# A change to a kernel

A Trainium2 kernel in raw Bass. Each change is traced through the code before it is run; then its result is given, and at the end why.

## The inputs

From the reference program:

~~~python
D_MODEL = 2048
BATCH = 1
SEQ = 256
DEPTH = 1
CHUNK = 64
Q_BLOCK = 128
ROPE_THETA = 500000.0
ROPE_FRACTION = 4
NORM_EPS = 1e-6
ATTN_HEAD_DIM = 128
ATTN_WIDTH = D_MODEL // 2
ATTN_HEADS = ATTN_WIDTH // ATTN_HEAD_DIM
ATTN_KV_HEADS = max(1, ATTN_HEADS // 4)
KV_WIDTH = ATTN_KV_HEADS * ATTN_HEAD_DIM
IDX_HEADS = 8
IDX_HEAD_DIM = 64
TOPK_MAX = 256
RWKV_HEAD_DIM = 64
RWKV_WIDTH = D_MODEL - ATTN_WIDTH
RWKV_HEADS = RWKV_WIDTH // RWKV_HEAD_DIM
DECAY_LORA = 64
ICLR_LORA = 64
GATE_LORA = 64
GN_EPS = 64e-5
MIX_WIDTH = ATTN_WIDTH + RWKV_WIDTH
D_FF = 5632
PROJ_SPLITS = (ATTN_WIDTH, KV_WIDTH, KV_WIDTH,
               IDX_HEADS * IDX_HEAD_DIM, IDX_HEAD_DIM, IDX_HEADS,
               RWKV_WIDTH, RWKV_WIDTH, RWKV_WIDTH,
               DECAY_LORA, ICLR_LORA, GATE_LORA)
PROJ_WIDTH = sum(PROJ_SPLITS)
kernel_name = 'hymba_dsa_rwkv7_macaron_block'
~~~

The reference program's inputs, by name, type and shape:

~~~text
x: float32 [1, 256, 2048]
ffn1_norm: float32 [1, 2048]
ffn1_w_gate: float32 [1, 2048, 5632]
ffn1_w_up: float32 [1, 2048, 5632]
ffn1_w_down: float32 [1, 5632, 2048]
mix_norm: float32 [1, 2048]
w_in: float32 [1, 2048, 5384]
w_out: float32 [1, 2048, 2048]
rwkv_mu_r: float32 [1, 1024]
rwkv_mu_k: float32 [1, 1024]
rwkv_mu_v: float32 [1, 1024]
rwkv_mu_w: float32 [1, 64]
rwkv_mu_a: float32 [1, 64]
rwkv_mu_g: float32 [1, 64]
rwkv_w0: float32 [1, 1024]
rwkv_w2: float32 [1, 64, 1024]
rwkv_a0: float32 [1, 1024]
rwkv_a2: float32 [1, 64, 1024]
rwkv_g2: float32 [1, 64, 1024]
rwkv_k_k: float32 [1, 1024]
rwkv_k_a: float32 [1, 1024]
rwkv_r_k: float32 [1, 16, 64]
rwkv_gn_gain: float32 [1, 1024]
rwkv_gn_bias: float32 [1, 1024]
ffn2_norm: float32 [1, 2048]
ffn2_w_gate: float32 [1, 2048, 5632]
ffn2_w_up: float32 [1, 2048, 5632]
ffn2_w_down: float32 [1, 5632, 2048]
final_norm: float32 [2048]
~~~

## The kernel

This version passes the check below. Parts that the changes do not touch are left out, as marked.

~~~python
from contextlib import ExitStack
import numpy as np
import concourse.bass as bass
from concourse import mybir
F32 = mybir.dt.float32
F32R = mybir.dt.float32r
ALU = mybir.AluOpType
ACT = mybir.ActivationFunctionType
AX = mybir.AxisListType
P = 128
D = 2048
S = 256
TB = S // P
F = 5632
COLS = 512
KD = D // P
# ... lines 17 to 19 left out
RW = 1024
NT = RW // P
SLOTS = 4
KT = 2
GD = KD // KT
GF = KF // KT
FC = F // COLS
DC = D // COLS
MIX_GROUPS = 11 * GD + DC * GD
AH = 8
KVW = 256
ATT_SCALE = float(P) ** -0.5
IDX_HEADS = 8
IDX_SCALE = (IDX_HEADS ** -0.5) * (64 ** -0.5)
TOPK = 64
TAKEN = -float(2.0 ** 127)
HIDDEN = -float(2.0 ** 126)
OFF = -1e30
RH = 16
C = 64
NCHUNK = S // C
# ... lines 41 to 69 left out
def build(nc, a, out):
    with ExitStack() as ctx:
# ... lines 72 to 81 left out
        raw = sb("raw", [P, SLOTS, KT, COLS])
        whi = sb("whi", [P, SLOTS, KT, COLS], F32R)
        wlo = sb("wlo", [P, SLOTS, KT, COLS], F32R)
        xh = sb("xh", [P, KD, S], F32R)
        xl = sb("xl", [P, KD, S], F32R)
        consts = sb("consts", [P, CONST_WIDTH])
        ident = consts[:, 0:128]
# ... lines 89 to 100 left out
        stage = sb("stage", [P, 2, TB, COLS])
        silu, act = stage[:, 0], stage[:, 1]
        fgain = stage[:, :, :, :].rearrange("p a b c -> p (a b c)")
        UNIT = NT * S * 4
        arena = sb("arena", [P, 11 * UNIT // 4])
        def at(name, shape, where, unit=0, plus=0, dt=F32):
            return nc.alloc_sbuf_tensor_at(name, shape, dt, offset=address[where.name] + unit * UNIT + plus)
        KB = 1024
        xs = at("xs", [P, TB, D], arena)
        hh = at("hh", [P, KF, S], arena, dt=F32R)
        hl = at("hl", [P, KF, S], arena, plus=KF * S * 4, dt=F32R)
        ar = at("ar", [P, 2, NT, S], arena, 0)
        kk, r = ar[:, 0, :, :], ar[:, 1, :, :]
        k, v = at("k", [P, NT, S], arena, 2), at("v", [P, NT, S], arena, 3)
        temp = at("temp", [P, 5, S], arena, 7)
        qk = at("qk", [P, 10, S], arena, plus=61 * KB)
        vals = at("vals", [P, TB, S], arena, plus=71 * KB)
        qi = at("qi", [P, 5, S], arena, plus=73 * KB)
        lora = at("lora", [P, 2, S], arena, plus=78 * KB)
# ... lines 120 to 131 stand in the diff
        lsum = at("lsum", [P, NT, S], arena, 5)
        pinv = at("pinv", [P, NT, S], arena, 5)
        bonus = at("bonus", [P, NT, S], arena, 5)
        iclr = at("iclr", [P, NT, S], arena, 6)
        gate = at("gate", [P, NT, S], xh, 1)
        hstat = at("hstat", [P, 3, S], stage, plus=4 * KB)
        ka1 = sb("ka1", [P, NT])
        pend = sb("pend", [P, NT * NCHUNK, 1])
        a_tok = at("a_tok", [P, TB, RW], arena, 3)
        v_tok = at("v_tok", [P, TB, RW], arena, 4)
        b_tok = at("b_tok", [P, TB, RW], arena, 0)
        k_tok = at("k_tok", [P, TB, RW], arena, 6)
        bx = at("bx", [P, 2 * RH, 2, C], whi)
        kx = at("kx", [P, 2 * RH, 2, C], wlo)
# ... lines 146 to 162 stand in the diff
        psB = pb("psB", [P, TB, COLS])
        psT = pb("psT", [P, 2 * COLS])
        psM = pb("psM", [P, 2 * COLS])
        pA, pB = (ps[:, :, :].rearrange("p b c -> p (b c)") for ps in (psA, psB))
        pT, pM = psT[:, :], psM[:, :]
        PER = 2 * GD
        m0 = FC * PER + DC * GF
        raw_landed = [sem(f"raw_landed{i}") for i in range(SLOTS)]
        hi_ready = sem("hi_ready")
# ... lines 172 to 196 left out
        round_full = sem("round_full")
# ... lines 198 to 204 left out
        def load_group(sp, src, base, n, per, j, ncol=COLS):
            g = base + j
            slot = g % SLOTS
            if not (isinstance(n, int) and g + n * per < SLOTS):
                sp.wait_ge(hi_ready, n * per + g - SLOTS + 1)
                sp.wait_ge(lo_ready, n * per + g - SLOTS + 1)
            sp.dma_start(raw[:, slot, :, 0:ncol], src).then_inc(raw_landed[slot], 16)
        def split_hi(base, n, per, j, ncol=COLS):
# ... lines 213 to 218 left out
            nc.scalar.copy(whi[:, slot, :, 0:ncol], raw[:, slot, :, 0:ncol]).then_inc(hi_ready, 1)
        def split_lo(base, n, per, j, ncol=COLS):
# ... lines 221 to 225 left out
            nc.vector.tensor_tensor(wlo[:, slot, :, 0:ncol], raw[:, slot, :, 0:ncol],
                                    whi[:, slot, :, 0:ncol].bitcast(F32), ALU.subtract).then_inc(lo_ready, 1)
        def wait_group(base, n, per, j):
            nc.tensor.wait_ge(lo_ready, n * per + base + j + 1)
        def project_tokens(ps, h, l, base, n, per, j, k0, first, last, ncol=COLS):
            wait_group(base, n, per, j)
            slot = (base + j) % SLOTS
            for t in range(KT):
                for tb in range(TB):
                    tok = slice(tb * P, tb * P + P)
# ... lines 236 to 242 left out
        def norm_act(f):
            if f == 0:
                nc.scalar.wait_ge(x_landed, 16)
            else:
                nc.scalar.wait_ge(x_added, DC * f)
            nc.scalar.activation(xs[:, 0, :], x[:, 0, :], ACT.Square, accum_out=ss[:, 0:1]).then_inc(square_ready, 1)
            nc.scalar.wait_ge(norm_step, 2 * f + 1)
            nc.scalar.activation(ss[:, 4:6], ss[:, 2:4], ACT.Sqrt).then_inc(root_ready, 1)
        def norm_dve(f):
            if f == 0:
                nc.vector.wait_ge(x_landed, 16)
            else:
                nc.vector.wait_ge(x_added, DC * f)
# ... lines 256 to 261 left out
            nc.vector.reciprocal(ss[:, 6:8], ss[:, 4:6]).then_inc(norm_step, 1)
# ... lines 263 to 267 left out
        def turn_norm(f):
            for q in range(KD // QK):
                nc.tensor.wait_ge(xs_ready, TB * (f + 1))
# ... lines 271 to 290 left out
        def norm_lo(f):
            for q in range(KD // QK):
                nc.vector.wait_ge(xh_ready, (KD // QK) * f + q + 1)
                ps = (psT, psM)[q % 2]
                for t in range(QK):
                    k = q * QK + t
                    g = f * KD + k
                    mm = nc.vector.scalar_tensor_tensor(xl[:, k, :], ps[:, t * S:t * S + S], pcol[:, g:g + 1],
# ... lines 299 to 434 left out
        def mix_load(sp):
            for j in range(GD):
                g = m0 + j
                slot = g % SLOTS
                sp.wait_ge(hi_ready, g - SLOTS + 1)
                sp.wait_ge(lo_ready, g - SLOTS + 1)
# ... lines 441 to 444 left out
            sp.wait_ge(x_added, DC)
            sp.dma_start(lora_w[0:64, :], a["rwkv_w2"]).then_inc(lora_landed, 16)
            sp.dma_start(lora_w[64:P, :], a["rwkv_a2"]).then_inc(lora_landed, 16)
            sp.dma_start(lora_g[0:64, :], a["rwkv_g2"]).then_inc(lora_landed, 16)
# ... lines 449 to 451 left out
        def out_load(sp, g0, g1):
            for g in range(g0, g1):
                c, j = g // GD, g % GD
                load_group(sp, rows(a["w_out"], j * KT)[:, :, c * COLS:(c + 1) * COLS], w0_out, 0, 0, g)
# ... lines 456 to 464 left out
        def project_small_tokens(ps, at, step, col, width, base, j, k0, first, last):
            slot = (base + j) % SLOTS
            for t in range(KT):
                for tb in range(TB):
                    tok = slice(tb * P, tb * P + P)
# ... lines 470 to 502 left out
        def tiles(ps):
            return ps[:, :].rearrange("p (t s) -> p t s", s=S)
        def in_out(c):
            nc.scalar.wait_ge(group_used, m0 + (c + 1) * GD)
            ps = (pA, pB)[c % 2]
            if c == 0:
# ... lines 509 to 511 left out
                last = nc.scalar.activation(widx[:, :, :], pA[:, 2 * S:2 * S + TB * IDX_HEADS]
                                            .rearrange("p (b h) -> p b h", b=TB), ACT.Copy, scale=IDX_SCALE)
            elif c < 7:
                half = 4 * ((c - 1) % 2)
                if c == 5:
                    full(nc.scalar, "bonus", 1)
                last = nc.scalar.copy((k, r, v)[(c - 1) // 2][:, half:half + 4, :], tiles(ps))
            elif c == 7:
                nc.scalar.copy(qk[:, 8:10, :], tiles(pB)[:, 0:2, :])
                last = nc.scalar.copy(vals[:, :, :], tiles(pB)[:, 2:4, :])
            elif c == 8:
                last = nc.scalar.copy(qi[:, 0:4, :], tiles(ps))
            else:
                last = nc.scalar.copy(qk[:, 4 * (c - 9):4 * (c - 8), :], tiles(ps))
            last.then_inc(in_read, 1)
# ... lines 527 to 544 stand in the diff
            if before[name, i]:
                nc.tensor.wait_ge(round_read[pair[name, i]], before[name, i])
            return PAIRS[pair[name, i]]
        def filled(mm):
            mm.then_inc(round_full, 1)
        def full(eng, name, i):
            eng.wait_ge(round_full, number[name, i] + 1)
            return PAIRS[pair[name, i]]
        def read(ins, name, i):
            ins.then_inc(round_read[pair[name, i]], 1)
        def stored(eng, name, i):
            eng.wait_ge(round_read[pair[name, i]], before[name, i] + 1)
        steps = {name: sem("done_" + name) for name in (
            "qi_roped", "q_roped", "score0_7", "max0", "max1", "exp0", "exp1", "prob0", "prob1",
            "att_hi0", "att_hi1", "lora_wa", "lora_g", "tanh", "gsig", "v1", "kk_sq", "kk_root", "kk_inv",
# ... lines 560 to 562 left out
        vector_step = sem("vector_step")
# ... lines 564 to 570 left out
        def need(eng, name):
            eng.wait_ge(steps[name], 1)
# ... lines 573 to 577 left out
        V, A, T = nc.vector, nc.scalar, nc.tensor
        def tt(out, a0, a1, op):
            return V.tensor_tensor(out, a0, a1, op)
        def vdone(ins, name):
            done(ins, name)
            after(name)
        def vread(ins, name, i):
            read(ins, name, i)
            stored(nc.vector, name, i)
        def adone(ins, name):
            done(ins, name)
            nc.scalar.wait_ge(steps[name], 1)
        def aread(ins, name, i):
            read(ins, name, i)
            stored(nc.scalar, name, i)
        def head_rows(h):
            return slice(64 * (h % 2), 64 * (h % 2) + 64)
        def rope(arr, swap_buf, cosv, sinv, rows_, nt, mask, tag):
            vdone(V.stream_shuffle(swap_buf, arr, mask), tag + "_swapped")
            cb = cosv.unsqueeze(1).to_broadcast([rows_, nt, S])
            sb_ = sinv.unsqueeze(1).to_broadcast([rows_, nt, S])
# ... lines 599 to 662 stand in the diff
            for i in range(2):
                ps = fill("idx", 2 * tb + i)
                for m in range(4):
                    h = 4 * i + m
                    at = (2 * (h % 2) + (h % 4) // 2) * S
# ... lines 668 to 701 stand in the diff
        def cols(name):
            c = 3 * KD + NT * _CHANNELS.index("rwkv_" + name)
            return pcol[:, c:c + NT]
        def chunks(arr):
            return arr[:, :, :].rearrange("p t (c s) -> p (t c) s", s=C)
        def lerp(arr, t0, n, tag, mus, rows_=P):
            part = arr[0:rows_, t0:t0 + n, :]
            diff = temp[0:rows_, 0:n, :]
            tt(diff[:, :, 1:S], part[:, :, 0:S - 1], part[:, :, 1:S], ALU.subtract)
            vdone(V.tensor_scalar(diff[:, :, 0:1], part[:, :, 0:1], -1.0, None, ALU.mult), tag + "_d")
            for t in range(n):
                last = V.scalar_tensor_tensor(part[:, t, :], diff[:, t, :], mus(t0 + t), part[:, t, :],
                                              ALU.mult, ALU.add)
            vdone(last, tag)
        def win_dve():
# ... lines 717 to 729 left out
            for t in range(NT):
                last = V.tensor_tensor_scan(lsum[:, t, :], keep, sw[:, t, :], 0.0, ALU.mult, ALU.add)
# ... lines 732 to 736 left out
            for t in range(NT):
                last = V.tensor_scalar(kk[:, t, :], k[:, t, :], col("k_k", t), None, ALU.mult)
# ... lines 739 to 751 left out
            for t in range(NT):
                last = V.tensor_scalar(ksq[:, t, :], iclr[:, t, :], col("k_a", t), ka1[:, t:t + 1],
# ... lines 754 to 763 left out
            for t in range(NT):
                last = V.scalar_tensor_tensor(ksq[:, t, :], r[:, t, :], col("r_k", t), k[:, t, :],
# ... lines 766 to 776 left out
            tt(a_dec[:, :, 1:C], a_dec[:, :, 1:C], chunks(pdec)[:, :, 0:C - 1], ALU.mult).then_inc(a_rest, 1)
# ... lines 778 to 805 left out
        def rope_heads(arr, swap_buf, tag):
            rope(arr, swap_buf, cos_q, sin_q, 32, arr.shape[1], [16 + i for i in range(16)] + list(range(16)), tag)
        def win_act():
# ... lines 809 to 813 left out
            def sigmoids(name, dst, bias, i):
                ps = full(A, name, i)
                for t in range(4):
                    last = A.activation(dst[:, 4 * i + t, :], tiles(ps)[:, t, :], ACT.Sigmoid,
                                        bias=col(bias, 4 * i + t))
# ... lines 819 to 844 left out
            for i in range(2):
                copy_tokens("at", a_tok, i)
            splits(78, NCH * GD)
            in_out(NCH - 1)
        def copy_tokens(name, dst, i):
            ps = full(A, name, i)
            aread(A.copy(dst[:, i, :], ps[:, :]), name, i)
        def rwkv_systems():
            for name, dst in (("bx", bx), ("kx", kx)):
                for i in range(4):
                    ps = full(V, name, i)
                    vread(tt(dst[:, 8 * i:8 * i + 8, :, :].rearrange("p j a t -> p j (a t)"),
                            ps[:, :].rearrange("p (j a) -> p j a", j=8),
                            mask2.unsqueeze(1).to_broadcast([P, 8, 2 * C]), ALU.mult), name, i)
# ... lines 859 to 871 stand in the diff
            for q in range(31):
                if q:
                    V.wait_ge(substituted, q)
                shape = [P, 31 - q, q + 1]
                tmp = subst[:, 0:(31 - q) * (q + 1)].rearrange("p (t s) -> p t s", s=q + 1)
                tt(tmp, nv[:, q, q + 1:32].unsqueeze(2).to_broadcast(shape),
                   tv[:, q, 0:q + 1].unsqueeze(1).to_broadcast(shape), ALU.mult).then_inc(multiplied, 1)
# ... lines 879 to 897 stand in the diff
                half, blk = c % 2, c // 2
                hp = slice(64 * half, 64 * half + 64)
                if c:
                    ps = full(V, "sa", c)
# ... lines 902 to 907 stand in the diff
                        vdone(tt(sdec[:, :, :], state[:, :, :], pend[:, c:32:4, :].to_broadcast([P, NT, C]),
                                ALU.mult), f"sdec{c}")
                    ps = full(V, "st", c)
                    s3 = ps[:, 0:COLS].rearrange("p (t v) -> p t v", v=C)
                    if c:
                        step = tt(state[:, :, :], sdec[:, :, :], s3, ALU.add)
                    else:
                        step = V.tensor_copy(state[:, :, :], s3)
                    vread(step, "st", c)
                if c:
                    need(V, f"y_intra{c}")
# ... lines 919 to 924 stand in the diff
                vread(V.scalar_tensor_tensor(yi, tiles(ps), -1.0 / C, yi, ALU.mult, ALU.add), "mean", i)
# ... lines 926 to 931 stand in the diff
            vdone(V.reciprocal(hstat[0:RH, 2, :], hstat[0:RH, 1, :]), "gn_inv")
            for i in range(2):
                ps = full(V, "vb", i)
                vread(tt(y[:, 4 * i:4 * i + 4, :], y[:, 4 * i:4 * i + 4, :], tiles(ps), ALU.mult), "vb", i)
            for i in range(2):
                stored(V, "vb", i)
            for t in range(NT):
                last = V.tensor_scalar(y[:, t, :], y[:, t, :], col("gn_gain", t), col("gn_bias", t),
                                       ALU.mult, ALU.add)
            vdone(last, "y_affine")
            for i in range(2):
                stored(V, "bonus", i)
            vdone(tt(y[:, :, :], y[:, :, :], bonus[:, :, :], ALU.add), "y_bonus")
            for i in range(2):
                stored(V, "g", i)
            vdone(tt(y[:, :, :], y[:, :, :], gate[:, :, :], ALU.mult), "y_gated")
            need(V, "mix_hi")
            vdone(tt(xl[:, NT:2 * NT, :], y[:, :, :], xh[:, NT:2 * NT, :].bitcast(F32), ALU.subtract), "mix_lo")
# ... lines 950 to 969 stand in the diff
                              ps[:, COLS:2 * COLS].rearrange("p (t s) -> p t s", s=C))
                if c:
# ... lines 972 to 977 stand in the diff
            adone(A.copy(xh[:, NT:2 * NT, :], y[:, :, :]), "mix_hi")
        def channel_rounds(name, lhs, rhs, width=S):
            for i in range(2):
                ps = fill(name, i)
                for t in range(4):
                    mm = T.matmul(ps[:, t * S:(t + 1) * S], lhs(4 * i + t), rhs, start=True, stop=True)
                filled(mm)
        def spread(name):
            for i in range(2):
                ps = fill(name, i)
                for t in range(4):
                    mm = T.matmul(ps[:, t * S:(t + 1) * S], to_channels[0:RH, 4 * i + t, :], hstat[0:RH, 2, :],
                                  start=True, stop=True)
                filled(mm)
        def head_sums(name, src):
# ... lines 993 to 1033 left out
        def systems_pe():
            T.wait_ge(in_read, NCH)
            for name, arr in (("bx", iclr), ("kx", k)):
                for i in range(4):
                    blk, par = i // 2, i % 2
                    hs = slice(64 * par, 64 * par + 64)
                    ps = fill(name, i)
                    for t in range(NT):
                        for half in range(2):
                            c = 2 * blk + half
                            mm = T.matmul(ps[64 * half:64 * half + 64, t * 2 * C:(t + 1) * 2 * C].rearrange(
                                              "p (a s) -> p a s", a=2),
                                          arr[hs, t, c * C:(c + 1) * C],
                                          ar[hs, :, t, c * C:(c + 1) * C],
# ... lines 1048 to 1058 stand in the diff
                stored(T, "vt", i)
            for i in range(4):
                stored(T, "kx", i)
            def by_chunk(name, lhs, rhs, extra=None):
                for blk in range(2):
                    ps = fill(name, blk)
                    for jj in range(RH):
                        for half in range(2):
                            hs = slice(64 * half, 64 * half + 64)
                            mm = T.matmul(ps[hs, jj * C:(jj + 1) * C], lhs(hs, blk, jj), rhs(hs, blk, jj),
                                          start=True, stop=True)
                    filled(mm)
            def hcol(jj):
                h = 2 * (jj % NT) + jj // NT
                return slice(h * C, h * C + C)
# ... lines 1074 to 1090 left out
            for i in range(2):
                stored(T, "m2", i)
                stored(T, "akv", i)
                stored(T, "at", i)
            by_chunk("sa0", lambda hs, b, jj: tt_all[hs, b * RH + jj, :], lambda hs, b, jj: akv[hs, b, jj * C:(jj + 1) * C])
            for blk in range(2):
                ps = fill("gt", blk)
                for half in range(2):
                    hs = slice(64 * half, 64 * half + 64)
                    for jj in range(RH):
                        par, t = jj // NT, jj % NT
                        mm = T.matmul(ps[64 * par:64 * par + 64, half * COLS + t * C:half * COLS + (t + 1) * C],
                                      a_tok[hs, blk, hcol(jj)], tt_all[hs, blk * RH + jj, :], start=True, stop=True)
                filled(mm)
            for i in range(2):
                stored(T, "gt", i)
# ... lines 1107 to 1112 stand in the diff
                if c:
                    stored(T, "st", c - 1)
                    ps = fill("sa", c)
                    for jj in range(RH):
                        par, t = jj // NT, jj % NT
                        ch = slice(64 * par, 64 * par + 64)
                        mm = T.matmul(ps[hs, jj * C:(jj + 1) * C],
                                      gt[ch, blk, half * COLS + t * C:half * COLS + (t + 1) * C], state[ch, t, :],
                                      start=True, stop=True)
                    filled(mm)
                ps = fill("ys", c)
                if c:
                    for jj in range(RH):
# ... lines 1126 to 1132 left out
                for jj in range(RH):
                    par, t = jj // NT, jj % NT
                    ch = slice(64 * par, 64 * par + 64)
                    out_ = ps[ch, COLS + t * C:COLS + (t + 1) * C]
                    j = blk * RH + jj
                    T.matmul(out_, sa[hs, jj * C:(jj + 1) * C], bx[hs, j, 1, :], start=True, stop=False)
                    mm = T.matmul(out_, v_tok[hs, blk, hcol(jj)], kx[hs, j, 1, :], start=False, stop=True)
                filled(mm)
                if c < NCHUNK - 1:
                    ps = fill("st", c)
                    for jj in range(RH):
                        par, t = jj // NT, jj % NT
                        ch = slice(64 * par, 64 * par + 64)
                        out_ = ps[ch, t * C:(t + 1) * C]
# ... lines 1147 to 1155 stand in the diff
            spread("vb")
        def mix_sp_dmas(eng):
            for i in range(4):
                stored(eng, "bx", i)
            for q in range(4):
                half = q % 2
                eng.dma_start(n_dram[q].rearrange("j s t -> s j t"),
# ... lines 1163 to 1170 stand in the diff
            eng.dma_start(t_dram[1].rearrange("q j s t -> (q j) (s t)"), tinv[:, :]).then_inc(inv_stored, 16)
            eng.wait_ge(inv_stored, 32)
            for q in range(4):
                half = q % 2
                eng.dma_start(tt_all[32 * q:32 * q + 32, :, 32 * half:32 * half + 32],
                              t_dram[0, q].rearrange("j s t -> s j t")).then_inc(inv_landed, 16)
                if half == 0:
                    eng.dma_start(t_plain[32 * q:32 * q + 32, :, :],
                                  t_dram[1, q].rearrange("j t s -> t j s")).then_inc(inv_landed, 16)
        def out_pe():
            need(T, "mix_lo")
            for i in range(TB):
                stored(T, "pv", i)
            for c in range(DC):
                if c >= 2:
                    T.wait_ge(x_added, DC + c - 1)
# ... lines 1187 to 1189 left out
        def out_act():
            for g in range(DC * GD):
                split_hi(w0_out, 0, 0, g)
        def out_dve():
            def add(c):
                V.wait_ge(group_used, w0_out + (c + 1) * GD)
                xc = x[:, :, c * COLS:(c + 1) * COLS]
                tt(xc, (psA, psB)[c % 2][:, :, :], xc, ALU.add).then_inc(x_added, 1)
            for g in range(DC * GD):
                split_lo(w0_out, 0, 0, g)
                if g > GD and g % GD == SLOTS - 1:
                    add(g // GD - 1)
            add(DC - 1)
# ... lines 1203 to 1209 stand in the diff
            norm_act(1)
# ... lines 1211 to 1217 stand in the diff
            for j in range(SLOTS):
                split_lo(m0, 0, 0, j, SMALL)
            norm_dve(1)
# ... lines 1221 to 1234 stand in the diff
        ffn1, ffn2 = a["ffn1"], a["ffn2"]
        base2 = FFN_GROUPS + MIX_GROUPS
        block = ctx.enter_context(nc.Block())
        @block.sync
        def _(sp):
            xv = a["x"].rearrange("(b p) d -> p b d", p=P)
            sp.dma_start(x[:, :, :], xv).then_inc(x_landed, 16)
            sp.dma_start(consts[:, :], a["consts"]).then_inc(const_landed, 16)
            n = 0
            for name in ("ffn1_norm", "mix_norm", "ffn2_norm"):
                sp.dma_start(prow[n:n + KD, :], a[name].rearrange("(k p) -> k p", p=P)).then_inc(const_landed, 16)
                n += KD
            for name in _CHANNELS:
                sp.dma_start(prow[n:n + NT, :], a[name].rearrange("(k p) -> k p", p=P)).then_inc(const_landed, 16)
# ... lines 1249 to 1255 left out
            sp.wait_ge(x_added, (3) * DC)
            sp.dma_start(fgain[:, :], a["final_norm"].rearrange("(o d) -> o d", o=1).to_broadcast([P, D]))\
                .then_inc(gain_landed, 16)
            sp.wait_ge(out_ready, TB)
            sp.dma_start(out.rearrange("(b p) d -> p b d", p=P), xs[:, :, :]).then_inc(out_stored, 16)
            sp.wait_ge(out_stored, 16)
        @block.scalar
        def _(act_engine):
# ... lines 1264 to 1276 left out
        def _(dve):
# ... lines 1278 to 1293 left out
            dve.wait_ge(xs_ready, TB * (4))
# ... lines 1295 to 1297 left out
        def _(pe):
            pe.wait_ge(const_landed, 16 * (8 + len(_CHANNELS)))
            nc.tensor.transpose(psM[:, 0:P], prow[:, :], ident)
            nc.tensor.transpose(psM[:, P:P + 2], prow2[:, :], ident[0:2, 0:2]).then_inc(params_turned, 1)
# ... lines 1302 to 1332 left out
~~~

## The check

Each version is built for the chip and then run in the instruction-level simulator with its race detector on. The run must end, and the outputs must be finite and agree with the reference within bounds. A version can fail by a data race, a semaphore race, a deadlock, NaN or inf, wrong values, a read of memory that it has not written, or a refusal by the build. The simulator fills memory that was never written with NaN and refuses most reads of bytes that still belong to an earlier tile. The race detector takes semaphore waits and drains, with what follows from them, as order. Queue order serves between TensorE's matmuls and transposes, except in the row-tile case below; on another engine it does not order a compute instruction's write after an earlier compute instruction's read, whatever the distance. It also counts as data races, when nothing orders them, two engines on one PSUM bank and 32-partition quadrant, reads included; two matmuls from different row tiles of one tiling mode into one bank and quadrant; and two Pool instructions in which different Q7 cores both read or both write the same 16 partitions, the cores being counted from each operand's start partition. A wait on an engine's compute instruction covers its earlier compute instructions. Most reads of SBUF or PSUM bytes last written under another tensor's name are refused, padding included.

## Change 1, to the kernel above

~~~diff
--- before.py
+++ after.py
@@ -120,12 +120,13 @@
         lora_w = at("lora_w", [P, RW], arena, plus=80 * KB)
         lora_g = at("lora_g", [P, RW], arena, plus=84 * KB)
         widx = sb("widx", [P, TB, IDX_HEADS])
-        att = at("att", [P, AH, S], raw, 0)
-        relu = at("relu", [P, IDX_HEADS, S], raw, 1)
+        att = (at("att0", [P, AH, P], raw, 1, 4 * KB), at("att1", [P, AH, S], raw, 0))
+        turned = at("turned", [P, AH, S], raw, 0)
+        relu = (at("relu0", [P, IDX_HEADS, P], stage, 0), at("relu1", [P, IDX_HEADS, S], raw, 0))
         prob_t = at("prob_t", [P, TB, AH, P], xl, 1)
         score = at("score", [P, TB, S], arena, 7)
         top8 = at("top8", [P, 8], arena, 7, 2 * KB)
-        top = at("top", [P, 3 * AH], arena, 7, 2 * KB + 64)
+        top = [at(f"top{i}", [P, 3 * AH], arena, 7, 2 * KB + 64 + 96 * i) for i in range(TB)]
         ksq = at("ksq", [P, NT, S], arena, 3)
         sw = at("sw", [P, NT, S], arena, 4)
         pdec = at("pdec", [P, NT, S], arena, 4)
@@ -146,17 +147,17 @@
         tt_all = at("tt_all", [P, 2 * RH, C], arena, 2)
         nsys = at("nsys", [P, 1024], arena, 10)
         tinv = at("tinv", [P, 1024], arena, 10, 4 * KB)
-        subst = at("subst", [P, 1024], arena, 8)
-        t_plain = at("t_plain", [P, 2 * RH, 32], arena, 8, 4 * KB)
-        xm = at("xm", [P, 2 * RH, 32], arena, 9)
-        sa = at("sa", [P, RW], arena, 9, 4 * KB)
-        akv = at("akv", [P, TB, RW], arena, 7)
-        sa0 = at("sa0", [P, TB, RW], xl, 1)
-        gt = at("gt", [P, TB, RW], stage)
+        subst = at("subst", [P, 1024], stage, 0, 4 * KB)
+        t_plain = at("t_plain", [P, 2 * RH, 32], raw, 1)
+        xm = at("xm", [P, 2 * RH, 32], arena, 9, KB)
+        akv = at("akv", [P, TB, RW], xl, 1)
+        sa0 = at("sa0", [P, TB, RW], stage)
+        gt = at("gt", [P, TB, RW], arena, 3)
         state = at("state", [P, NT, C], arena, 10)
         sdec = at("sdec", [P, NT, C], arena, 10, 2 * KB)
-        y = at("y", [P, NT, S], arena, 7)
-        ysq = at("ysq", [P, NT, S], arena, 8)
+        sa = at("sa", [P, RW], arena, 10, 4 * KB)
+        y = at("y", [P, NT, S], arena, 2)
+        ysq = at("ysq", [P, NT, S], arena, 3)
         n_dram = nc.dram_tensor("n_dram", [4, 2 * RH, 32, 32], F32, kind="Internal").ap()
         t_dram = nc.dram_tensor("t_dram", [2, 4, 2 * RH, 32, 32], F32, kind="Internal").ap()
         psA = pb("psA", [P, TB, COLS])
@@ -527,18 +528,18 @@
         PAIRS = (pA, pB, pT, pM)
         early = [("z", 0), ("z", 1), ("za", 0), ("za", 1), ("kn", 0), ("kb", 0), ("kb", 1), ("bonus", 0), ("bonus", 1),
                  ("vt", 0), ("vt", 1), ("at", 0), ("at", 1)]
-        names = [("bx", i) for i in range(4)] + [("kx", i) for i in range(4)]
-        names += [("idx", 0), ("idx", 1), ("bt", 0), ("bt", 1), ("kt", 0), ("kt", 1), ("g", 0), ("g", 1),
-                  ("idx", 2), ("idx", 3), ("qk", 0), ("pt", 0), ("pv", 0),
-                  ("qk", 1), ("qk", 2), ("pt", 1), ("pt", 2), ("pv", 1)]
-        names += [("akv", 0), ("akv", 1), ("m1", 0), ("m1", 1), ("m2", 0), ("m2", 1), ("sa0", 0), ("sa0", 1),
-                  ("gt", 0), ("gt", 1)]
-        for c in range(NCHUNK):
-            names += [("sa", c)] * (c > 0) + [("ys", c)] + [("st", c)] * (c < NCHUNK - 1)
-        names += [("mean", 0), ("mean", 1), ("var", 0), ("vb", 0), ("vb", 1)]
-        number = {name: n for n, name in enumerate(early + names)}
+        by_turns = [("bx", i) for i in range(4)] + [("kx", i) for i in range(4)]
+        by_turns += [("idx", 0), ("idx", 1), ("g", 0), ("g", 1), ("bt", 0), ("bt", 1), ("kt", 0), ("kt", 1),
+                     ("idx", 2), ("idx", 3), ("akv", 0), ("akv", 1), ("m1", 0), ("m1", 1), ("m2", 0), ("m2", 1),
+                     ("sa0", 0), ("sa0", 1), ("gt", 0), ("gt", 1)]
+        late = [("qk", 0, 0), ("qk", 1, 1), ("ys", 0, 2), ("st", 0, 3), ("qk", 2, 0),
+                ("sa", 1, 2), ("ys", 1, 3), ("st", 1, 2), ("pt", 0, 1), ("sa", 2, 3), ("ys", 2, 2), ("st", 2, 3),
+                ("pv", 0, 0), ("sa", 3, 2), ("ys", 3, 3), ("pt", 1, 1), ("pt", 2, 0),
+                ("mean", 0, 2), ("mean", 1, 3), ("pv", 1, 1), ("var", 0, 2), ("vb", 0, 0), ("vb", 1, 3)]
+        number = {name: n for n, name in enumerate(early + by_turns + [(name, i) for name, i, _ in late])}
         pair = {name: 2 + n % 2 for n, name in enumerate(early)}
-        pair.update({name: n % 4 for n, name in enumerate(names)})
+        pair.update({name: n % 4 for n, name in enumerate(by_turns)})
+        pair.update({(name, i): p for name, i, p in late})
         before = {name: sum(pair[other] == pair[name] and number[other] < number[name] for other in number)
                   for name in number}
         def fill(name, i):
@@ -599,64 +600,69 @@
             vdone(tt(swap_buf, swap_buf, sb_, ALU.mult), tag + "_sin")
             vdone(tt(arr, arr, cb, ALU.mult), tag + "_cos")
             vdone(tt(arr, arr, swap_buf, ALU.add), tag + "_roped")
-        def attention_dve():
-            for tb in range(TB):
-                nk = (tb + 1) * P
-                sc = score[:, tb, 0:nk]
-                for i in range(2):
-                    stored(V, "idx", 2 * tb + i)
-                for h in range(IDX_HEADS):
-                    src = relu[:, 4 * (h // 4) + 2 * (h % 2) + (h % 4) // 2, 0:nk]
-                    if h == 0:
-                        step = V.tensor_scalar(sc, src, widx[:, tb, 0:1], None, ALU.mult)
-                    else:
-                        step = V.scalar_tensor_tensor(sc, src, widx[:, tb, h:h + 1], sc, ALU.mult, ALU.add)
-                    vdone(step, f"score{tb}_{h}")
-                vdone(V.memset(score[0:64, tb, nk - 64:nk], HIDDEN), f"hidden{tb}")
-                for i in range(TOPK // 8):
-                    vdone(V.max(top8[:, :], sc), f"top{tb}_{i}")
-                    vdone(V.match_replace(sc, top8[:, :], sc, TAKEN), f"taken{tb}_{i}")
-                vdone(V.tensor_scalar(sc, sc, TAKEN, OFF, ALU.not_equal, ALU.mult), f"bias{tb}")
-                for i in range(1 + tb):
-                    hs = AH // (1 + tb)
-                    ps = full(V, "qk", tb + i)
-                    vread(V.scalar_tensor_tensor(att[:, i * hs:(i + 1) * hs, 0:nk],
-                                                ps[:, 0:hs * nk].rearrange("p (h k) -> p h k", k=nk), ATT_SCALE,
-                                                sc.unsqueeze(1).to_broadcast([P, hs, nk]), ALU.mult, ALU.add),
-                         "qk", tb + i)
-                vdone(V.tensor_reduce(top[:, 0:AH], att[:, :, 0:nk], AX.X, ALU.max, negate=True), f"max{tb}")
-                need(V, f"exp{tb}")
-                vdone(V.reciprocal(top[:, 2 * AH:3 * AH], top[:, AH:2 * AH]), f"recip{tb}")
-                vdone(tt(att[:, :, 0:nk], att[:, :, 0:nk],
-                        top[:, 2 * AH:3 * AH].unsqueeze(2).to_broadcast([P, AH, nk]), ALU.mult), f"prob{tb}")
-                need(V, f"att_hi{tb}")
-                ps = PAIRS[pair["pv", tb]]
-                vread(tt(xl[:, 0:AH, tb * P:tb * P + P], ps[:, :].rearrange("p (h q) -> p h q", q=P),
-                        xh[:, 0:AH, tb * P:tb * P + P].bitcast(F32), ALU.subtract), "pv", tb)
+        def scores_dve(tb):
+            nk = (tb + 1) * P
+            sc = score[:, tb, 0:nk]
+            for i in range(2):
+                stored(V, "idx", 2 * tb + i)
+            for h in range(IDX_HEADS):
+                src = relu[tb][:, 4 * (h // 4) + 2 * (h % 2) + (h % 4) // 2, 0:nk]
+                if h == 0:
+                    step = V.tensor_scalar(sc, src, widx[:, tb, 0:1], None, ALU.mult)
+                else:
+                    step = V.scalar_tensor_tensor(sc, src, widx[:, tb, h:h + 1], sc, ALU.mult, ALU.add)
+                vdone(step, f"score{tb}_{h}")
+            vdone(V.memset(score[0:64, tb, nk - 64:nk], HIDDEN), f"hidden{tb}")
+            for i in range(TOPK // 8):
+                vdone(V.max(top8[:, :], sc), f"top{tb}_{i}")
+                vdone(V.match_replace(sc, top8[:, :], sc, TAKEN), f"taken{tb}_{i}")
+            vdone(V.tensor_scalar(sc, sc, TAKEN, OFF, ALU.not_equal, ALU.mult), f"bias{tb}")
+        def logits_dve(tb):
+            nk = (tb + 1) * P
+            hs = AH // (1 + tb)
+            for i in range(1 + tb):
+                ps = full(V, "qk", tb + i)
+                vread(V.scalar_tensor_tensor(att[tb][:, i * hs:(i + 1) * hs, 0:nk],
+                                             ps[:, 0:hs * nk].rearrange("p (h k) -> p h k", k=nk), ATT_SCALE,
+                                             score[:, tb, 0:nk].unsqueeze(1).to_broadcast([P, hs, nk]),
+                                             ALU.mult, ALU.add), "qk", tb + i)
+            vdone(V.tensor_reduce(top[tb][:, 0:AH], att[tb][:, :, 0:nk], AX.X, ALU.max, negate=True), f"max{tb}")
+        def probabilities_dve(tb):
+            nk = (tb + 1) * P
+            need(V, f"exp{tb}")
+            vdone(V.reciprocal(top[tb][:, 2 * AH:3 * AH], top[tb][:, AH:2 * AH]), f"recip{tb}")
+            vdone(tt(att[tb][:, :, 0:nk], att[tb][:, :, 0:nk],
+                     top[tb][:, 2 * AH:3 * AH].unsqueeze(2).to_broadcast([P, AH, nk]), ALU.mult), f"prob{tb}")
+        def attended_lo(tb):
+            need(V, f"att_hi{tb}")
+            ps = PAIRS[pair["pv", tb]]
+            vread(tt(xl[:, 0:AH, tb * P:tb * P + P], ps[:, :].rearrange("p (h q) -> p h q", q=P),
+                     xh[:, 0:AH, tb * P:tb * P + P].bitcast(F32), ALU.subtract), "pv", tb)
         def index_act(tb):
             nk = (tb + 1) * P
             for i in range(2):
                 ps = full(A, "idx", 2 * tb + i)
                 if tb:
-                    need(A, f"score{tb - 1}_{IDX_HEADS - 1}")
-                aread(A.activation(relu[:, 4 * i:4 * i + 4, 0:nk], tiles(ps)[:, :, 0:nk], ACT.Relu),
+                    need(A, "q_roped")
+                aread(A.activation(relu[tb][:, 4 * i:4 * i + 4, 0:nk], tiles(ps)[:, :, 0:nk], ACT.Relu),
                       "idx", 2 * tb + i)
-        def attention_act():
-            for tb in range(TB):
-                nk = (tb + 1) * P
-                need(A, f"max{tb}")
-                for h in range(AH):
-                    last = A.activation(att[:, h, 0:nk], att[:, h, 0:nk], ACT.Exp, bias=top[:, h:h + 1],
-                                        accum_out=top[:, AH + h:AH + h + 1])
-                adone(last, f"exp{tb}")
-                for i in range(1 + tb):
-                    ps = full(A, "pt", tb + i)
-                    if tb and i == 0:
-                        stored(A, "pv", 0)
-                    aread(A.copy(prob_t[:, i, :, :], ps[:, :].rearrange("p (h q) -> p h q", q=P)), "pt", tb + i)
-                ps = full(A, "pv", tb)
-                adone(A.copy(xh[:, 0:AH, tb * P:tb * P + P], ps[:, :].rearrange("p (h q) -> p h q", q=P)),
-                     f"att_hi{tb}")
+        def exponentials_act(tb):
+            nk = (tb + 1) * P
+            need(A, f"max{tb}")
+            for h in range(AH):
+                last = A.activation(att[tb][:, h, 0:nk], att[tb][:, h, 0:nk], ACT.Exp, bias=top[tb][:, h:h + 1],
+                                    accum_out=top[tb][:, AH + h:AH + h + 1])
+            adone(last, f"exp{tb}")
+        def turned_probabilities_act(tb):
+            for i in range(1 + tb):
+                ps = full(A, "pt", tb + i)
+                if tb and i == 0:
+                    full(A, "pv", 0)
+                aread(A.copy(prob_t[:, i, :, :], ps[:, :].rearrange("p (h q) -> p h q", q=P)), "pt", tb + i)
+        def attended_hi(tb):
+            ps = full(A, "pv", tb)
+            adone(A.copy(xh[:, 0:AH, tb * P:tb * P + P], ps[:, :].rearrange("p (h q) -> p h q", q=P)),
+                  f"att_hi{tb}")
         def index_pe(tb):
             nk = (tb + 1) * P
             tok = slice(tb * P, tb * P + P)
@@ -668,34 +674,32 @@
                     mm = T.matmul(ps[:, at:at + nk], qi[head_rows(h), h // 2, tok], qi[head_rows(h), 4, 0:nk],
                                   start=True, stop=True)
                 filled(mm)
-        def attention_pe():
-            need(T, "q_roped")
-            for tb in range(TB):
-                nk = (tb + 1) * P
-                tok = slice(tb * P, tb * P + P)
-                hs = AH // (1 + tb)
+        def logits_pe(tb, i):
+            nk = (tb + 1) * P
+            hs = AH // (1 + tb)
+            ps = fill("qk", tb + i)
+            for m in range(hs):
+                h = i * hs + m
+                mm = T.matmul(ps[:, m * nk:(m + 1) * nk], qk[:, h, tb * P:tb * P + P], qk[:, 8 + h // 4, 0:nk],
+                              start=True, stop=True)
+            filled(mm)
+        def turn_probabilities_pe(tb):
+            need(T, f"prob{tb}")
+            for i in range(1 + tb):
+                ps = fill("pt", tb + i)
+                for h in range(AH):
+                    mm = T.transpose(ps[:, h * P:(h + 1) * P], att[tb][:, h, i * P:(i + 1) * P], ident)
+                filled(mm)
+        def attend_pe(tb):
+            ps = fill("pv", tb)
+            for i in range(1 + tb):
+                stored(T, "pt", tb + i)
+            for gr in range(2):
                 for i in range(1 + tb):
-                    ps = fill("qk", tb + i)
-                    for k in range(hs):
-                        h = i * hs + k
-                        mm = T.matmul(ps[:, k * nk:(k + 1) * nk], qk[:, h, tok], qk[:, 8 + h // 4, 0:nk],
-                                      start=True, stop=True)
-                    filled(mm)
-                need(T, f"prob{tb}")
-                for i in range(1 + tb):
-                    ps = fill("pt", tb + i)
-                    for h in range(AH):
-                        mm = T.transpose(ps[:, h * P:(h + 1) * P], att[:, h, i * P:(i + 1) * P], ident)
-                    filled(mm)
-                ps = fill("pv", tb)
-                for i in range(1 + tb):
-                    stored(T, "pt", tb + i)
-                for gr in range(2):
-                    for i in range(1 + tb):
-                        mm = T.matmul(ps[:, gr * COLS:(gr + 1) * COLS], vals[:, i, gr * P:(gr + 1) * P],
-                                      prob_t[:, i, 4 * gr:4 * gr + 4, :].rearrange("p h q -> p (h q)"),
-                                      start=(i == 0), stop=(i == tb))
-                filled(mm)
+                    mm = T.matmul(ps[:, gr * COLS:(gr + 1) * COLS], vals[:, i, gr * P:(gr + 1) * P],
+                                  prob_t[:, i, 4 * gr:4 * gr + 4, :].rearrange("p h q -> p (h q)"),
+                                  start=(i == 0), stop=(i == tb))
+            filled(mm)
         def col(name, t):
             c = 3 * KD + NT * _CHANNELS.index("rwkv_" + name) + t
             return pcol[:, c:c + 1]
@@ -859,13 +863,11 @@
             pe_ = pend[:, :, :].to_broadcast([P, NT * NCHUNK, C])
             vdone(tt(chunks(iclr), chunks(iclr), pe_, ALU.mult), "b_end")
             vdone(tt(chunks(k), chunks(k), pe_, ALU.mult), "k_end")
-            rope_heads(qk[0:32, 0:8, :], att[0:32, :, :], "q")
+            rope_heads(qk[0:32, 0:8, :], turned[0:32, :, :], "q")
         def rwkv_dve():
             stored(V, "g", 1)
             vdone(V.memset(tinv[:, :], 0.0), "t_zero")
             vdone(V.memset(tinv[:, 0:1024:33], 1.0), "t_one")
-            stored(V, "kt", 1)
-            vdone(V.memset(tt_all[:, :, :], 0.0), "tt_zero")
             V.wait_ge(sys_landed, 16)
             tv = tinv[:, :].rearrange("p (t s) -> p t s", s=32)
             nv = nsys[:, :].rearrange("p (s t) -> p s t", t=32)
@@ -879,19 +881,12 @@
                 V.wait_ge(multiplied, q + 1)
                 tt(tv[:, q + 1:32, 0:q + 1], tv[:, q + 1:32, 0:q + 1], tmp, ALU.add).then_inc(substituted, 1)
             V.wait_ge(substituted, 31)
+            stored(V, "kt", 1)
+            vdone(V.memset(tt_all[:, :, :], 0.0), "tt_zero")
             vdone(V.tensor_copy(subst[:, :].rearrange("p (s t) -> p s t", t=32),
                                tv.rearrange("p t s -> p s t")), "t_turned")
-            for i in range(2):
-                ps = full(V, "m1", i)
-                vread(V.tensor_copy(xm[64 * i + 32:64 * i + 64, :, :],
-                                   ps[64 * i + 32:64 * i + 64, :].rearrange("p (j s) -> p j s", s=32)), "m1", i)
-            for i in range(2):
-                ps = full(V, "m2", i)
-                vread(V.tensor_copy(tt_all[64 * i:64 * i + 32, :, 32:64],
-                                   ps[64 * i:64 * i + 32, :].rearrange("p (j s) -> p j s", s=32)), "m2", i)
-            for i in range(2):
-                ps = full(V, "sa0", i)
-                vread(V.tensor_copy(sa0[:, i, :], ps[:, :]), "sa0", i)
+            scores_dve(0)
+            scores_dve(1)
             for i in range(2):
                 stored(V, "sa0", i)
             for c in range(NCHUNK):
@@ -902,6 +897,7 @@
                     vread(tt(sa[hp, :], sa0[hp, blk, :], ps[hp, :], ALU.add), "sa", c)
                 else:
                     vdone(V.tensor_copy(sa[hp, :], sa0[hp, 0, :]), "sa_first")
+                    logits_dve(0)
                 if c < NCHUNK - 1:
                     if c:
                         stored(V, "st", c - 1)
@@ -919,6 +915,14 @@
                     ps = PAIRS[pair["ys", c]]
                     yc = y[:, :, c * C:(c + 1) * C]
                     vread(tt(yc, yc, ps[:, 0:COLS].rearrange("p (t s) -> p t s", s=C), ALU.add), "ys", c)
+                if c == 0:
+                    logits_dve(1)
+                elif c == 1:
+                    probabilities_dve(0)
+                elif c == 2:
+                    probabilities_dve(1)
+                else:
+                    attended_lo(0)
             for i in range(2):
                 ps = full(V, "mean", i)
                 yi = y[:, 4 * i:4 * i + 4, :]
@@ -926,6 +930,7 @@
             for i in range(2):
                 stored(V, "mean", i)
             vdone(tt(ysq[:, :, :], y[:, :, :], y[:, :, :], ALU.mult), "y_sq")
+            attended_lo(1)
             ps = full(V, "var", 0)
             vread(V.tensor_scalar(hstat[0:RH, 0, :], ps[0:RH, 0:S], 1.0 / C, GN_EPS, ALU.mult, ALU.add), "var", 0)
             need(V, "gn_root")
@@ -950,20 +955,26 @@
         def systems_act():
             index_act(0)
             for i in range(2):
-                copy_tokens("bt", b_tok, i)
-            for i in range(2):
-                copy_tokens("kt", k_tok, i)
-            for i in range(2):
                 ps = full(A, "g", i)
                 aread(A.copy(gate[:, 4 * i:4 * i + 4, :], tiles(ps)), "g", i)
+            for name, dst in (("bt", b_tok), ("kt", k_tok)):
+                for i in range(2):
+                    copy_tokens(name, dst, i)
             index_act(1)
+            for i in range(2):
+                copy_tokens("akv", akv, i)
         def rwkv_act():
             for i in range(2):
-                ps = full(A, "akv", i)
-                aread(A.copy(akv[:, i, :], ps[:, :]), "akv", i)
-            for i in range(2):
-                ps = full(A, "gt", i)
-                aread(A.copy(gt[:, i, :], ps[:, :]), "gt", i)
+                ps = full(A, "m1", i)
+                rows_ = slice(64 * i + 32, 64 * i + 64)
+                aread(A.copy(xm[rows_, :, :], ps[rows_, :].rearrange("p (j s) -> p j s", s=32)), "m1", i)
+            for i in range(2):
+                ps = full(A, "m2", i)
+                rows_ = slice(64 * i, 64 * i + 32)
+                aread(A.copy(tt_all[rows_, :, 32:64], ps[rows_, :].rearrange("p (j s) -> p j s", s=32)), "m2", i)
+            for name, dst in (("sa0", sa0), ("gt", gt)):
+                for i in range(2):
+                    copy_tokens(name, dst, i)
             for c in range(NCHUNK):
                 ps = full(A, "ys", c)
                 step = A.copy(y[:, :, c * C:(c + 1) * C],
@@ -972,6 +983,16 @@
                     adone(step, f"y_intra{c}")
                 else:
                     aread(step, "ys", 0)
+                if c == 0:
+                    exponentials_act(0)
+                elif c == 1:
+                    turned_probabilities_act(0)
+                elif c == 2:
+                    exponentials_act(1)
+                    attended_hi(0)
+                else:
+                    turned_probabilities_act(1)
+                    attended_hi(1)
             stored(A, "var", 0)
             adone(A.activation(hstat[0:RH, 1, :], hstat[0:RH, 0, :], ACT.Sqrt), "gn_root")
             need(A, "y_gated")
@@ -1048,11 +1069,11 @@
                                           start=True, stop=True)
                     filled(mm)
             index_pe(0)
+            channel_rounds("g", lambda t: lora_g[0:64, t * P:(t + 1) * P], lora[0:64, 1, :])
             need(T, "b_end")
             turn_tokens("bt", lambda t, i: iclr[:, t, i * P:(i + 1) * P])
             need(T, "k_end")
             turn_tokens("kt", lambda t, i: k[:, t, i * P:(i + 1) * P])
-            channel_rounds("g", lambda t: lora_g[0:64, t * P:(t + 1) * P], lora[0:64, 1, :])
             index_pe(1)
         def rwkv_pe():
             for i in range(2):
@@ -1107,6 +1128,9 @@
                 stored(T, "bt", i)
                 stored(T, "kt", i)
                 stored(T, "sa0", i)
+            need(T, "q_roped")
+            logits_pe(0, 0)
+            logits_pe(1, 0)
             for c in range(NCHUNK):
                 half, blk = c % 2, c // 2
                 hs = slice(64 * half, 64 * half + 64)
@@ -1147,9 +1171,18 @@
                         T.matmul(out_, b_tok[hs, blk, hcol(jj)], sa[hs, jj * C:(jj + 1) * C], start=True, stop=False)
                         mm = T.matmul(out_, k_tok[hs, blk, hcol(jj)], v_tok[hs, blk, hcol(jj)], start=False, stop=True)
                     filled(mm)
+                if c == 0:
+                    logits_pe(1, 1)
+                elif c == 1:
+                    turn_probabilities_pe(0)
+                elif c == 2:
+                    attend_pe(0)
+                else:
+                    turn_probabilities_pe(1)
             for c in range(NCHUNK):
                 stored(T, "ys", c)
             within_heads("mean", y)
+            attend_pe(1)
             need(T, "y_sq")
             head_sums("var", ysq)
             need(T, "gn_inv")
@@ -1163,8 +1196,6 @@
                               bx[32 * q:32 * q + 32, :, 0, 32 * half:32 * half + 32]).then_inc(sys_stored, 16)
             eng.wait_ge(sys_stored, 64)
             eng.dma_start(nsys[:, :], n_dram.rearrange("q j s t -> (q j) (s t)")).then_inc(sys_landed, 16)
-            full(eng, "pt", 2)
-            out_load(eng, 0, SLOTS)
             need(eng, "t_turned")
             need(eng, "tt_zero")
             eng.dma_start(t_dram[0].rearrange("q j s t -> (q j) (s t)"), subst[:, :]).then_inc(inv_stored, 16)
@@ -1203,7 +1234,8 @@
         def mix_load_all(sp):
             mix_load(sp)
             mix_sp_dmas(sp)
-            out_load(sp, SLOTS, DC * GD)
+            full(sp, "pt", 2)
+            out_load(sp, 0, DC * GD)
         def mix_act():
             for j in range(SLOTS):
                 split_hi(m0, 0, 0, j, SMALL)
@@ -1211,7 +1243,6 @@
             norm_hi(1)
             win_act()
             systems_act()
-            attention_act()
             rwkv_act()
             out_act()
         def mix_dve():
@@ -1221,14 +1252,12 @@
             norm_lo(1)
             win_dve()
             rwkv_systems()
-            attention_dve()
             rwkv_dve()
             out_dve()
         def mix_pe():
             turn_norm(1)
             win_pe()
             systems_pe()
-            attention_pe()
             rwkv_pe()
             out_pe()
         added_before_down = [0, 2 * DC]
~~~

### Trace

1. The hunks in order.
 - Allocations: `UNIT` is 8·256·4 = 8 KiB. att0 is raw 12–16 KiB; att1, turned and relu1 are raw 0–8; relu0 is stage 0–4; `top` splits in two.
 - Allocations, second part: subst is stage 4–8, t_plain raw 8–12, xm arena 73–77, akv xl 8–16, sa0 stage 0–8, gt arena unit 3, sa arena 84–88, y unit 2, ysq unit 3.
 - Round tables: `by_turns` rotates over four PSUM pairs; `late` fixes a pair by hand.
 - Attention is split into `scores_dve`, `logits_dve`, `probabilities_dve`, `attended_lo` and the ACT and PE pieces. `index_act` now waits for "q_roped" instead of `score{tb-1}_7`.
 - `rwkv_dve`: tt_zero moves after the substitution, the scores come after "t_turned", and the m1, m2 and sa0 copies leave for ACT.
 - The chunk loops on DVE, ACT and PE gain attention pieces; "g" moves ahead of "bt".
 - `out_load` now starts after `mix_sp_dmas`, still behind "pt" 2; the `attention_*` calls are removed.

2. Can the hand-placed PSUM pairs deadlock? `late` begins qk0→0, qk1→1, ys0→2, st0→3, qk2→0.
 - PE fills qk0 and qk1, then chunk 0, then qk2, which needs the DVE read of qk0. DVE does `logits_dve(0)` right after "sa_first", before it needs st0.
 - At c=1, PE needs "prob0". DVE makes it after adding ys1, which PE has already filled; "exp0" comes from ACT at c=0.
 - At c=2, ACT runs `exponentials_act(1)` before `attended_hi(0)`. DVE needs "exp1" and PE needs the pt0 read for pv0, so this proceeds.
 - At c=3, pt2 on pair 0 waits for the pv0 read, made by `attended_lo(0)` at the end of DVE's c=3. That follows sa3 and ys3, which PE filled earlier.
 - pv1 on pair 1 follows pt1. PE does `attend_pe(1)` before `need(T, "y_sq")`, and DVE's `attended_lo(1)` comes after "y_sq", so no cycle closes.

3. The moved tt_zero: tt_all is unit 2, where k lives. `stored(V, "kt", 1)` stands before the memset, so the last PE read of k is over. The SP queue needs "tt_zero" before it loads tt_all. This closes.

4. gt lies on a_tok (both unit 3). Does gt round 0's copy overwrite a_tok while round 1 still reads it? `gt[:, 0, :]` is the first 4 KiB, that is a_tok[:, 0, :]; round 1 reads `a_tok[hs, 1, hcol(jj)]`, the second 4 KiB. Round 0's copy waits for round 0's matmuls, and gt[:,1] waits for round 1. The halves are disjoint.

5. The other new places.
 - xm covers 73–77 KiB over qi (73–78). qi is last read by `index_pe(1)`, before m1 on PE. vals ends at 73, so it survives.
 - score (56–58 KiB), the `top` pieces just above 58 KiB and qk (61–71) no longer lie under akv or y.
 - akv and prob_t share xl 8–16. The first prob_t write follows pt0, which follows the sa0 matmuls that read akv.
 - y on tt_all: the first y write follows ys0's fill, after all sa0 and gt matmuls.
 - sa on tinv: "sa_first" follows `stored(V, "sa0", i)`, whose matmuls need the reloaded tt_all, hence the store of tinv.
 - sa0[:,1,:] on subst: the store of subst is waited for by `eng.wait_ge(inv_stored, 32)` before the reloads.

6. raw: relu1 on turned is guarded by `need(A, "q_roped")`. att1 on relu1 is written by DVE after its own completed scores. t_plain at 8–12 and att0 at 12–16 are disjoint. `full(sp, "pt", 2)` covers the PE transposes of both att tensors before `out_load` refills raw. This closes.

7. stage 0–4 KiB: relu0 is [P, 8, 128] F32 = 4 KiB at offset 0. sa0 is [P, 2, 1024] F32 at offset 0, so `sa0[:, 0, :]` is exactly relu0's bytes. The reader of relu0 is DVE's `scores_dve(0)`, through `src = relu[tb][:, 4 * (h // 4) + ..., 0:nk]`, eight instructions for h = 0..7. The writer of sa0 is ACT's `copy_tokens("sa0", sa0, 0)`. Are the two ordered?

8. The reader's position: DVE finishes "t_turned", then runs `scores_dve(0)` and `scores_dve(1)`, and only then waits for `stored(V, "sa0", i)`. That wait orders sa0 before DVE's later reads; it does not order the relu0 reads before sa0's write.

9. The writer's chain, traced backwards.
 - ACT's copy waits on `full(A, "sa0", 0)`, an increment by PE.
 - PE's sa0 fill has pair 24 mod 4 = 0. Its `before` wait counts the earlier rounds on pair 0: bx0, kx0, idx0, bt0, idx2, m1 0 and early rounds on other pairs only. bx and kx are read by DVE in `rwkv_systems`, before the scores; idx, bt, m1 and m2 are read by ACT.
 - PE also waits for akv, m2 and at to be stored: `stored(T, "m2", i)`, `stored(T, "akv", i)`, `stored(T, "at", i)`. m2 and akv are ACT reads here, and the at copy is ACT's too.
 - m1 and m2 depend on the reloaded inverse blocks, whose DMAs need "t_turned" and "tt_zero". Both precede the first score on DVE.

10. Correction to step 9: `early` rounds use pairs 2 and 3, so they do not enter pair 0's count. idx2 deserves a second look: its ACT read comes in `index_act(1)`, which formerly waited for `score0_7`. That wait would have ordered the scores before everything later on ACT. It now reads `need(A, "q_roped")`, which DVE signals at the end of `rwkv_systems`, well before the scores.

11. Could another printed line restore the order? `rwkv_act` runs m1, m2, sa0, gt with only `full` and `aread`. The next ACT wait on attention progress is `need(A, "max0")`, in `exponentials_act(0)`, after sa0 is already written. The lines of `rwkv_pe` between `hcol` and the m2 waits are left out, but they are unchanged from a version in which attention had finished beforehand, and the printed consumer of `score0_7` was the removed ACT wait.

12. So the relu0 reads on DVE and the ACT write to `sa0[:, 0, :]` share only the common ancestor "t_turned". The Trainium skill's architecture page says engines run in parallel and meet only through semaphores, and that unsynchronised access to the same memory is a real hazard. Time may separate them: between "t_turned" and sa0 stand two waited DMA stages, each about 2 µs of fixed cost in the skill's DMA page, plus m1 and m2, while the eight relu0 reads come first on DVE. In simulated time the reads would then get relu0's data, so values need not go wrong, but the detector counts waits and not elapsed time.

13. Remaining operand legality: `A.copy(xm[rows_, ...], ps[rows_, ...])` at rows 32–64 and 96–128 starts in the same quadrant on both sides, reads PSUM and writes F32 SBUF, which ScalarE may do. The row slices of m2 start at 0 and 64 likewise. Nothing there stops the build.

14. Weighing: PSUM rotation, the chunk interleaving and most overlays close. The one open place is relu0 under sa0: a write after read between DVE and ACT, left without a wait on any schedule in the printed lines. The forecast is a data race on stage 0–4 KiB.

Verdict before the run: it fails with a data race (chance of passing: 9 in 100).

### Result

The version failed with a data race.

~~~text
RaceCondition: Single-core race (core 0)
WRITE(sa0_94) without proper synchronization with prior op READ(relu0_65) which is DVE instruction #603, but this WRITE is only synchronized with DVE instructions through #602.
Prior Instruction I-4436 : DVE TensorScalarPtr wait:S[round_read1]>=3 out=[dt.float32@score_68_set:[[512, 128], [1, 128]]] in=[dt.float32@relu0_65_set:[[1024, 128], [1, 128]], dt.float32@widx_set:[[16, 128], [1, 1]]] op0=AluOpType.mult reverse0=False op1=AluOpType.bypass reverse1=False apply_transpose=False is_tensor_scalar_addr=False is_scalar_tensor_tensor=False is_tensor_tensor_scan=False negate_second_output=False  update:S[vector_step]++1
Current Instruction I-2605 : ACT TensorCopy wait:S[round_full]>=38 out=[dt.float32@sa0_94_set:[[2048, 128], [1, 1024]]] in=[dt.float32@psA_set:[[1024, 128], [1, 1024]]]  update:S[round_read0]++1
~~~

## Trying a fix

Steps 7 to 12 found this: DVE #603 is `score0_0`, reading relu0 after waiting `round_read1` >= 3. ACT's sa0 copy waits only for `round_full` >= 38 (13 + 24 + 1), which reaches #602. ACT must wait for `score0_7`, directly before the sa0 copies.

~~~diff
--- before.py
+++ after.py
@@ -973,4 +973,5 @@
                 rows_ = slice(64 * i, 64 * i + 32)
                 aread(A.copy(tt_all[rows_, :, 32:64], ps[rows_, :].rearrange("p (j s) -> p j s", s=32)), "m2", i)
+            need(A, "score0_7")
             for name, dst in (("sa0", sa0), ("gt", gt)):
                 for i in range(2):
~~~

`score0_7` is still in `steps` and marks the last relu0 read, so the wait orders all eight reads before the write. DVE reaches it needing only idx reads that ACT made in `systems_act`, and m1 and m2 are copied first, so no cycle closes. No space or round count moves. The other overlays printed close through waits such as `q_roped`, round waits, DMA waits and DVE's waits for its own steps; a second fault hidden in left-out lines is the remaining risk. Chance of passing: 83 in 100.

The patched version passed the check.

The pass confirms that `need(A, "score0_7")` closes the race in the simulator; the patched version was not run on a chip. It cures the fault, giving up any overlap of ACT's sa0 and gt copies with the eight instructions that read relu0; the rest of `scores_dve(0)` may still run beside them. The forecast's "needing only idx reads" is false: DVE also waits at `stored(V, "g", 1)`, `V.wait_ge(sys_landed, 16)` and `stored(V, "kt", 1)`. Nor must the wait stand "directly before" the copies; before m1 would order them too.

## Why change 1 failed

The rule, from the check's text, is that only semaphore waits and drains, with what follows from them, order ACT's write after DVE's read.

In the passing kernel `relu` lay in `raw` and `sa0` in `xl`, and DVE itself copied `sa0` after attention, so these two accesses met neither on the same bytes nor on two engines.

On a chip, the skill's architecture page calls unsynchronised access a real hazard. DMA round trips probably delay the write past the reads, so whether values would change is not run.

The trace in hindsight. Steps 7 to 10 decided it: equal bytes in `stage`, the chain that stops at "t_turned", and the ACT wait swapped for "q_roped". Step 9's listing of `early` rounds in pair 0's count is corrected by step 10: those rounds use pairs 2 and 3. Step 11 rested partly on left-out lines of `rwkv_pe`; the message settles that they add no order beyond #602. Step 9's claim that m1 and m2 depend on the reloaded blocks also rests on left-out lines. The patched version passed, which settles, for the simulator, the doubts closed in steps 2 to 6 and 13. Step 12's remark that values need not go wrong is not run.

To carry over. When a change lays a buffer written by one engine over a buffer read by another, trace the writer's waits back and check that they order the write after the last read. A wait that the change drops or replaces is one place to look.
